# Choice of scratch slots for the last four attention heads' probability planes in the MLA branch

A Trainium2 kernel in Tile, reviewed for correctness before it was run.

## The reference

~~~python
import math
import jax, jax.numpy as jnp
from jax import lax
import numpy as np
D_MODEL = 2048
BATCH = 1
SEQ = 256
DEPTH = 1
CHUNK = 64
LEFT_CHUNKS = 8
BAND = (LEFT_CHUNKS + 1) * CHUNK
MEM_LEN = 256
A_HEADS = 16
A_HEAD_DIM = 64
A_WIDTH = A_HEADS * A_HEAD_DIM
MAX_REL = 128
B_HEADS = 16
QK_NOPE = 128
QK_ROPE = 64
V_HEAD = 128
Q_LORA = 512
KV_LORA = 512
ROPE_THETA = 10000.0
B_WIDTH = B_HEADS * V_HEAD
Q_BLOCK = 128
X_HEADS = 4
X_HEAD_DIM = D_MODEL // X_HEADS
D_FF = 5504
N_BRANCH = 2
IN_SPLITS = (A_WIDTH, 2 * A_WIDTH, 3 * A_WIDTH, 3 * A_WIDTH + Q_LORA,
             3 * A_WIDTH + Q_LORA + KV_LORA + QK_ROPE)
IN_COLS = 3 * A_WIDTH + Q_LORA + KV_LORA + QK_ROPE + N_BRANCH * D_MODEL
ALPHA = (2.0 * DEPTH) ** 0.25
BETA = (8.0 * DEPTH) ** -0.25
LN_EPS = 1e-5
RMS_EPS = 1e-6
NEG_INF = -1e30
kernel_name = 'hybrid_chunked_mla_macaron_deepnorm'
def layer_norm(x, g, b):
    xf = x.astype(jnp.float32)
    mu = xf.mean(-1, keepdims=True)
    var = jnp.square(xf - mu).mean(-1, keepdims=True)
    y = (xf - mu) * lax.rsqrt(var + LN_EPS) * g.astype(jnp.float32) + b.astype(jnp.float32)
    return y.astype(x.dtype)
def rms_norm(x, g):
    xf = x.astype(jnp.float32)
    y = xf * lax.rsqrt(jnp.square(xf).mean(-1, keepdims=True) + RMS_EPS) * g.astype(jnp.float32)
    return y.astype(x.dtype)
def swiglu_ffn(x, w_in, w_out):
    g, u = jnp.split(x @ w_in, 2, axis=-1)
    return (jax.nn.silu(g) * u) @ w_out
def rope_tables(seq_len, dim):
    inv = 1.0 / (ROPE_THETA ** (jnp.arange(0, dim, 2, dtype=jnp.float32) / dim))
    ang = jnp.arange(seq_len, dtype=jnp.float32)[:, None] * inv[None, :]
    return jnp.cos(ang)[:, None, :], jnp.sin(ang)[:, None, :]
def apply_rope(x, cos, sin):
    x1, x2 = jnp.split(x.astype(jnp.float32), 2, axis=-1)
    return jnp.concatenate([x1 * cos - x2 * sin, x2 * cos + x1 * sin], axis=-1).astype(x.dtype)
def chunked_relbias_attention(q, k, v, rel_bias):
    b, s, h, d = q.shape
    nc = s // CHUNK
    qc = q.reshape(b, nc, CHUNK, h, d)
    def band(t):
        tc = t.reshape(b, nc, CHUNK, h, d)
        tp = jnp.pad(tc, ((0, 0), (LEFT_CHUNKS, 0), (0, 0), (0, 0), (0, 0)))
        return jnp.concatenate([tp[:, j:j + nc] for j in range(LEFT_CHUNKS + 1)], axis=2)
    kb, vb = band(k), band(v)
    scores = jnp.einsum('bcqhd,bckhd->bchqk', qc, kb).astype(jnp.float32) / math.sqrt(d)
    qi = jnp.arange(CHUNK)[:, None]
    kj = jnp.arange(BAND)[None, :]
    dist = LEFT_CHUNKS * CHUNK + qi - kj
    idx = jnp.clip(dist, -MAX_REL, MAX_REL) + MAX_REL
    bias = rel_bias.astype(jnp.float32)[:, idx]
    key_chunk = jnp.arange(nc)[:, None] - LEFT_CHUNKS + kj // CHUNK
    valid = key_chunk >= 0
    scores = jnp.where(valid[None, :, None, None, :], scores + bias[None, None], NEG_INF)
    p = jax.nn.softmax(scores, axis=-1).astype(v.dtype)
    o = jnp.einsum('bchqk,bckhd->bcqhd', p, vb)
    return o.reshape(b, s, h * d)
def mla_attention(q_lat, kv_lat, q_a_norm, w_q_b, kv_a_norm, w_kv_b, cos, sin):
    b, s, _ = q_lat.shape
    c_q = rms_norm(q_lat, q_a_norm)
    q = (c_q @ w_q_b).reshape(b, s, B_HEADS, QK_NOPE + QK_ROPE)
    q_nope, q_pe = jnp.split(q, [QK_NOPE], axis=-1)
    q = jnp.concatenate([q_nope, apply_rope(q_pe, cos, sin)], axis=-1)
    c_kv, k_pe = jnp.split(kv_lat, [KV_LORA], axis=-1)
    c_kv = rms_norm(c_kv, kv_a_norm)
    kv = (c_kv @ w_kv_b).reshape(b, s, B_HEADS, QK_NOPE + V_HEAD)
    k_nope, v = jnp.split(kv, [QK_NOPE], axis=-1)
    k_pe = apply_rope(k_pe[:, :, None, :], cos, sin)
    k = jnp.concatenate([k_nope, jnp.broadcast_to(k_pe, (b, s, B_HEADS, QK_ROPE))], axis=-1)
    scale = (QK_NOPE + QK_ROPE) ** -0.5
    nb = s // Q_BLOCK
    q_blocks = jnp.moveaxis(q.reshape(b, nb, Q_BLOCK, B_HEADS, QK_NOPE + QK_ROPE), 1, 0)
    key_chunk = jnp.arange(s) // CHUNK
    def block(args):
        qb, start = args
        sc = jnp.einsum('bqhd,bkhd->bhqk', qb, k).astype(jnp.float32) * scale
        q_chunk = (start + jnp.arange(Q_BLOCK)) // CHUNK
        allowed = key_chunk[None, :] <= q_chunk[:, None]
        sc = jnp.where(allowed[None, None], sc, NEG_INF)
        p = jax.nn.softmax(sc, axis=-1).astype(v.dtype)
        return jnp.einsum('bhqk,bkhd->bqhd', p, v)
    starts = jnp.arange(nb, dtype=jnp.int32) * Q_BLOCK
    o = lax.map(block, (q_blocks, starts))
    return jnp.moveaxis(o, 0, 1).reshape(b, s, B_WIDTH)
def hybrid_mixer(u, w_in, gate_bias, rel_bias, q_a_norm, w_q_b, kv_a_norm, w_kv_b,
                 w_o_a, w_o_b, w_out, cos, sin):
    b, s, _ = u.shape
    proj = u @ w_in
    qa, ka, va, q_lat, kv_lat, gates = jnp.split(proj, list(IN_SPLITS), axis=-1)
    shp = (b, s, A_HEADS, A_HEAD_DIM)
    y_a = chunked_relbias_attention(qa.reshape(shp), ka.reshape(shp), va.reshape(shp), rel_bias) @ w_o_a
    y_b = mla_attention(q_lat, kv_lat, q_a_norm, w_q_b, kv_a_norm, w_kv_b, cos, sin) @ w_o_b
    g = jax.nn.sigmoid((gates + gate_bias).astype(jnp.float32)).astype(u.dtype)
    g_a, g_b = jnp.split(g, 2, axis=-1)
    return (g_a * y_a + g_b * y_b) @ w_out
def memory_cross_attention(h, mem, mem_ln_g, mem_ln_b, w_xq, w_xkv, w_xo):
    b, s, _ = h.shape
    m_len = mem.shape[1]
    m = layer_norm(mem, mem_ln_g, mem_ln_b)
    q = (h @ w_xq).reshape(b, s, X_HEADS, X_HEAD_DIM)
    kv = (m @ w_xkv).reshape(b, m_len, 2, X_HEADS, X_HEAD_DIM)
    k, v = kv[:, :, 0], kv[:, :, 1]
    sc = jnp.einsum('bqhd,bkhd->bhqk', q, k).astype(jnp.float32) / math.sqrt(X_HEAD_DIM)
    p = jax.nn.softmax(sc, axis=-1).astype(v.dtype)
    o = jnp.einsum('bhqk,bkhd->bqhd', p, v).reshape(b, s, D_MODEL)
    return o @ w_xo
def setup_inputs(seed: int = 0) -> dict:
    key = jax.random.key(seed)
    ks = iter(jax.random.split(key, 40))
    def nrm(shape, scale):
        return jax.random.normal(next(ks), shape, jnp.float32) * scale
    def gain(shape):
        return 1.0 + nrm(shape, 0.02)
    L, D = DEPTH, D_MODEL
    x = nrm((BATCH, SEQ, D), 1.0)
    mem = nrm((BATCH, MEM_LEN, D), 1.0)
    ffn1_w_in = nrm((L, D, 2 * D_FF), D ** -0.5)
    ffn1_w_out = nrm((L, D_FF, D), BETA * D_FF ** -0.5)
    ln_ffn1_g = gain((L, D))
    ln_ffn1_b = nrm((L, D), 0.02)
    w_in = jnp.concatenate([
        nrm((L, D, 2 * A_WIDTH), D ** -0.5),
        nrm((L, D, A_WIDTH), BETA * D ** -0.5),
        nrm((L, D, Q_LORA + KV_LORA + QK_ROPE), D ** -0.5),
        nrm((L, D, N_BRANCH * D), D ** -0.5),
    ], axis=-1)
    gate_bias = nrm((L, N_BRANCH * D), 0.02)
    rel_bias = nrm((L, A_HEADS, 2 * MAX_REL + 1), 0.3)
    q_a_norm = gain((L, Q_LORA))
    w_q_b = nrm((L, Q_LORA, B_HEADS * (QK_NOPE + QK_ROPE)), Q_LORA ** -0.5)
    kv_a_norm = gain((L, KV_LORA))
    kv_scale = jnp.concatenate([jnp.ones((QK_NOPE,), jnp.float32), jnp.full((V_HEAD,), BETA, jnp.float32)])
    w_kv_b = (nrm((L, KV_LORA, B_HEADS, QK_NOPE + V_HEAD), KV_LORA ** -0.5) * kv_scale
              ).reshape(L, KV_LORA, B_HEADS * (QK_NOPE + V_HEAD))
    w_o_a = nrm((L, A_WIDTH, D), BETA * A_WIDTH ** -0.5)
    w_o_b = nrm((L, B_WIDTH, D), BETA * B_WIDTH ** -0.5)
    w_out = nrm((L, D, D), BETA * D ** -0.5)
    ln_mix_g = gain((L, D))
    ln_mix_b = nrm((L, D), 0.02)
    mem_ln_g = gain((L, D))
    mem_ln_b = nrm((L, D), 0.02)
    w_xq = nrm((L, D, D), D ** -0.5)
    xkv_scale = jnp.array([1.0, BETA], jnp.float32)[:, None, None]
    w_xkv = (nrm((L, D, 2, X_HEADS, X_HEAD_DIM), D ** -0.5) * xkv_scale).reshape(L, D, 2 * D)
    w_xo = nrm((L, D, D), BETA * D ** -0.5)
    ln_x_g = gain((L, D))
    ln_x_b = nrm((L, D), 0.02)
    ffn2_w_in = nrm((L, D, 2 * D_FF), D ** -0.5)
    ffn2_w_out = nrm((L, D_FF, D), BETA * D_FF ** -0.5)
    ln_ffn2_g = gain((L, D))
    ln_ffn2_b = nrm((L, D), 0.02)
    return {'x': x, 'mem': mem,
            'ffn1_w_in': ffn1_w_in, 'ffn1_w_out': ffn1_w_out, 'ln_ffn1_g': ln_ffn1_g, 'ln_ffn1_b': ln_ffn1_b,
            'w_in': w_in, 'gate_bias': gate_bias, 'rel_bias': rel_bias,
            'q_a_norm': q_a_norm, 'w_q_b': w_q_b, 'kv_a_norm': kv_a_norm, 'w_kv_b': w_kv_b,
            'w_o_a': w_o_a, 'w_o_b': w_o_b, 'w_out': w_out, 'ln_mix_g': ln_mix_g, 'ln_mix_b': ln_mix_b,
            'mem_ln_g': mem_ln_g, 'mem_ln_b': mem_ln_b, 'w_xq': w_xq, 'w_xkv': w_xkv, 'w_xo': w_xo,
            'ln_x_g': ln_x_g, 'ln_x_b': ln_x_b,
            'ffn2_w_in': ffn2_w_in, 'ffn2_w_out': ffn2_w_out, 'ln_ffn2_g': ln_ffn2_g, 'ln_ffn2_b': ln_ffn2_b}
def reference(x, mem, ffn1_w_in, ffn1_w_out, ln_ffn1_g, ln_ffn1_b,
              w_in, gate_bias, rel_bias, q_a_norm, w_q_b, kv_a_norm, w_kv_b,
              w_o_a, w_o_b, w_out, ln_mix_g, ln_mix_b,
              mem_ln_g, mem_ln_b, w_xq, w_xkv, w_xo, ln_x_g, ln_x_b,
              ffn2_w_in, ffn2_w_out, ln_ffn2_g, ln_ffn2_b):
    cos, sin = rope_tables(x.shape[1], QK_ROPE)
    h = x
    for l in range(DEPTH):
        h = layer_norm(ALPHA * h + 0.5 * swiglu_ffn(h, ffn1_w_in[l], ffn1_w_out[l]), ln_ffn1_g[l], ln_ffn1_b[l])
        mix = hybrid_mixer(h, w_in[l], gate_bias[l], rel_bias[l], q_a_norm[l], w_q_b[l], kv_a_norm[l],
                           w_kv_b[l], w_o_a[l], w_o_b[l], w_out[l], cos, sin)
        h = layer_norm(ALPHA * h + mix, ln_mix_g[l], ln_mix_b[l])
        xa = memory_cross_attention(h, mem, mem_ln_g[l], mem_ln_b[l], w_xq[l], w_xkv[l], w_xo[l])
        h = layer_norm(ALPHA * h + xa, ln_x_g[l], ln_x_b[l])
        h = layer_norm(ALPHA * h + 0.5 * swiglu_ffn(h, ffn2_w_in[l], ffn2_w_out[l]), ln_ffn2_g[l], ln_ffn2_b[l])
    return h
_drawn_inputs = setup_inputs
def setup_inputs(seed=0):
    import zlib
    import numpy as np
    out = dict(_drawn_inputs(seed))
    spreads = {}
    factors = {'ln_ffn1_g': 2.826,
     'ln_ffn1_b': 2.689,
     'gate_bias': 8.0,
     'rel_bias': 8.0,
     'q_a_norm': 8.0,
     'w_q_b': 4.834,
     'kv_a_norm': 8.0,
     'w_kv_b': 3.293,
     'w_o_a': 3.795,
     'w_o_b': 3.805,
     'w_out': 2.71,
     'ln_mix_g': 2.884,
     'ln_mix_b': 2.84,
     'mem_ln_g': 8.0,
     'mem_ln_b': 30.789,
     'ln_x_g': 2.864,
     'ln_x_b': 2.792,
     'ln_ffn2_g': 7.638,
     'ln_ffn2_b': 7.952}
    for name, (base, spread) in spreads.items():
        noise = np.random.default_rng([zlib.crc32(name.encode()), seed]).standard_normal(out[name].shape)
        drawn = base * np.exp(spread * noise) if base else spread * noise
        out[name] = __import__('jax').numpy.asarray(drawn.astype(out[name].dtype))
    for name, factor in factors.items():
        out[name] = (out[name] * factor).astype(out[name].dtype)
    return out
~~~

## The kernel before

This version produced NaN or inf:

~~~text
NonfiniteError: T0_1240_8146 has 1 nan elements, 0.0030517578125%
~~~

Parts that the change does not touch are left out, as marked.

~~~python
import math
from contextlib import ExitStack, nullcontext
import concourse.bass as bass
import concourse.tile as tile
from concourse import mybir
from concourse.masks import make_identity
from concourse._compat import with_exitstack
F32 = mybir.dt.float32
F32R = mybir.dt.float32r
I32 = mybir.dt.int32
U16 = mybir.dt.uint16
AF = mybir.ActivationFunctionType
ALU = mybir.AluOpType
AX = mybir.AxisListType
PSUM = bass.MemoryType.PSUM
P = 128
S = 256
D = 2048
KT = D // P
D_FF = 5504
NF = D_FF // P
NG = D_FF // 512
F_SPLIT = (24, 19)
SUMS_IN = {2: ("X0", 0), 4: ("X0", 1), 6: None}
AT_FIRST = 4, 6
SUMS_OUT = ({3: ("X1", 0), 5: ("X1", 1), 7: ("X0", 0), 9: ("X0", 1)},
            {3: ("X1", 0), 5: ("X1", 1), 7: ("X0", 0)})
SUMS_YB = {4: ("T0", 0), 6: ("T0", 1), 2: None}
AT_YB = (2, 4, 6), (4, 6)
SUMS_XV = {4: ("H5", 0), 6: ("H5", 1), 2: None}
SUMS_XO = {2: None, 4: ("H2", 0), 6: ("H2", 1)}
AT_XV = (4, 6), (2, 4, 6)
SUM_HOME = ("X2", "X3"),
A_HEADS, A_DIM = 16, 64
B_HEADS, NOPE, ROPE, V_DIM = 16, 128, 64, 128
X_HEADS, X_DIM = 4, 512
LORA = 512
MAX_REL = 128
ALPHA = 2.0 ** 0.25
LN_EPS = 1e-5
RMS_EPS = 1e-6
NEG = -1e30
MAGIC = 0x5F3759DF
UNITS = 2
SOON, NEAR, LATE = 400, 100, -400
WARM = 9
HEADS = ("H4", "H5", "X2", "X3")
PASSES = ((0, 0), (0, 1), (1, 0))
VEC = {}
# ... lines 50 to 57 left out
N_VEC = _n
GB = ["ln_ffn1", "ln_mix", "ln_x", "ln_ffn2"]
# ... lines 60 to 72 left out
class Kernel:
    def __init__(self, ctx, tc, t, out):
        self.tc, self.nc, self.t, self.out = tc, tc.nc, t, out
        def pool(name, bufs=1, **kw):
            return ctx.enter_context(tc.tile_pool(name=name, bufs=bufs, **kw))
# ... lines 78 to 94 left out
    def block(self, tag, shape=(P, 8, S), dt=F32):
        return self.blocks.tile(list(shape), dt, tag=tag, name=self.name(tag))
    def act(self, tags):
        return Act([self.block(g, (P, 4, 2, S), F32R) for g in tags])
    def w2(self, shape=(P, 512), dt=F32):
        return self.work.tile(list(shape), dt, tag="w2", bufs=6, name=self.name("w2"))
    def w1(self, shape=(P, S), dt=F32):
        return self.work.tile(list(shape), dt, tag="w1", bufs=6, name=self.name("w1"))
    def sm(self, tag, n, dt=F32, bufs=None):
        return self.small.tile([P, n], dt, tag=tag, name=self.name(tag), **({"bufs": bufs} if bufs else {}))
    def mm_tile(self):
        return self.ps_mm.tile([P, 512], F32, tag="mm", name=self.name("mm"))
    def at_tile(self):
        return self.ps_at.tile([P, 512], F32, tag="at", name=self.name("at"))
# ... lines 109 to 290 left out
    def ln_begin(self, n=4):
        return self.small.tile([P, 5, 6], F32, tag="bn", name=self.name("bn"))[:, :n, :]
# ... lines 293 to 357 left out
    def setup(self):
# ... lines 359 to 362 left out
        self.vecs = self.const.tile([P, N_VEC], F32, name="vecs")
        self.ident = self.const.tile([P, P], F32, name="ident")
        make_identity(nc, self.ident)
        self.mask = self.const.tile([P, 3 * P], F32, name="mask")
        nc.gpsimd.memset(self.mask, 0.0)
        self.mask_out(self.mask)
        self.krope = self.const.tile([P, 2, S], F32, name="krope")
        nc.gpsimd.memset(self.krope, 0.0)
        self.h = [self.res.tile([P, D], F32, tag=f"h{i}", name=f"h{i}") for i in range(2)]
# ... lines 372 to 428 left out
    def raw_tile(self):
        return self.wraw.tile([P, 2048], F32, tag="raw", name=self.name("raw"))
    def unit(self):
        return (self.whi.tile([P, 2048], F32R, tag="hi", name=self.name("hi")),
                self.wlo.tile([P, 2048], F32R, tag="lo", name=self.name("lo")))
# ... lines 434 to 699 left out
    def mixer(self, xT, st, steps):
        nc, t = self.nc, self.t
        SPANS = ((0, P), (P, 3 * P))
# ... lines 703 to 757 left out
                for k in range(2):
                    l = self.lat[:, tt, k, :]
                    nc.vector.tensor_tensor(l, lqs["add"][tt, k], lps[tt, k], ALU.add)
                    nc.scalar.activation(self.w2(), l, AF.Square, accum_out=v[:, 2 * tt + k:2 * tt + k + 1])
            nc.vector.tensor_scalar(v, v, 1.0 / LORA, RMS_EPS, ALU.mult, ALU.add)
            self.rsqrt(v, y, a)
            for tt in range(2):
                for k in range(2):
                    l, r = self.lat[:, tt, k, :], y[:, 2 * tt + k:2 * tt + k + 1]
                    if k:
                        nc.vector.tensor_scalar(l, l, r, None, ALU.mult)
                    else:
                        nc.scalar.mul(l, l, r)
        def lat_turn(k, b):
            def fn():
                if k + b == 0:
                    self.c = self.act(["X0", "X1"])
                ps = self.at_tile()
                for i in range(2):
                    j, p = 2 * b + i, ps[:, i * S:(i + 1) * S]
                    for tt in range(2):
                        nc.tensor.transpose(p[:, tt * P:(tt + 1) * P],
                                            self.lat[:, tt, k, j * P:(j + 1) * P], self.ident)
                    gain = self.vec(("q_a_norm", "kv_a_norm")[k], j)
                    hi, lo = (self.c.at(half, 4 * k + j) for half in (0, 1))
                    with self.prio(SOON):
                        nc.scalar.mul(hi, p, gain)
                        nc.vector.scalar_tensor_tensor(lo, p, gain, hi.bitcast(F32), ALU.mult, ALU.subtract)
            return fn
        self.pair_group(0, t["w_lat"][0], 512, KT, xT, SUMS_IN, fx, lps, lqs, None, SUM_HOME + ("H5",))
        self.add(lat_scale, prio=SOON)
        def swap(dst, src, q=nc.sync):
            for b in range(4):
                q.dma_start(dst[32 * b:32 * b + 32], src[32 * (b ^ 1):32 * (b ^ 1) + 32])
        def kpe(w):
            both = w[0].rearrange("p (k m) -> p k m", k=KT)
            with self.prio(SOON):
                nc.scalar.copy(both[:, :, 64:], w[1].rearrange("p (k m) -> p k m", k=KT)[:, :, 64:].bitcast(F32))
            rope = self.rotation()
            ps = self.at_tile()
            for kt in range(KT):
                nc.tensor.matmul(ps, both[:, kt, :], xT().both(kt), start=(kt == 0), stop=(kt == KT - 1))
            a, b = self.total(ps), self.w1()
            for j in range(2):
                nc.gpsimd.dma_start(b[64 * j:64 * j + 64], a[64 * (1 - j):64 * (1 - j) + 64])
            nc.vector.tensor_tensor(a, a, b, ALU.add)
            c = self.w1()
            swap(c, a, nc.gpsimd)
            nc.vector.tensor_tensor(a, a, rope[:, 0, :], ALU.mult)
            nc.vector.tensor_tensor(c, c, rope[:, 1, :], ALU.mult)
            for j in range(2):
                rows = slice(64 * j, 64 * j + 64)
                nc.vector.tensor_tensor(self.krope[rows, j, :], a[rows], c[rows], ALU.add)
        self.add(kpe, t["w_kpe"][0])
        qk, sc, pt = {}, {}, {}
        oA = {}
        def a_proj(i, side=((), ())):
            def one(k):
                def fn(w):
                    ps = self.mm_tile()
                    self.mm_wide(ps, w, xT())
                    qk[i, k] = self.total(ps)
                return fn
            for k in range(2):
                self.add(one(k), t["w_qk"][i, k])
                for f in side[k]:
                    self.add(f)
        def scores(parts, spans_q):
            ps = self.at_tile()
            for c0, tt, nk in spans_q:
                for j, (q, k) in enumerate(parts):
                    nc.tensor.matmul(ps[:, c0:c0 + nk], q[:, tt * P:(tt + 1) * P], k[:, :nk],
                                     start=(j == 0), stop=(j == len(parts) - 1))
            return ps
        CAUSAL = ((0, 0, P), (P, 1, S))
        rel = {}
        def load_rel(i):
            if i == 0:
                rel["t"] = self.block("X3", (P, 2, 2, 3 * P))
            if i < A_HEADS // 2:
                b = rel["t"][:, i % 2]
                nc.gpsimd.dma_start(b, t["bias"][2 * i:2 * i + 2].rearrange("j p k -> p j k"))
                for c in (64, 320):
                    nc.gpsimd.memset(b[0:64, :, c:c + 64], NEG)
        def a_scores(i):
            def fn():
                load_rel(i + 1)
                for j in range(2):
                    bias = rel["t"][:, i % 2, j, :]
                    rows = slice(64 * j, 64 * j + 64)
                    ps = scores([(qk[i, 0][rows], qk[i, 1][rows])], CAUSAL)
                    s = self.w2()
                    with self.prio(NEAR):
                        nc.vector.scalar_tensor_tensor(s[:, :3 * P], ps[:, :3 * P], 1.0 / math.sqrt(A_DIM), bias,
                                                       ALU.mult, ALU.add)
                        self.softmax(s, SPANS)
                    sc[i, j] = s
                for j in range(2 if i + 1 < NA else 0):
                    pt[i, j] = self.w2()
                    self.planes(sc[i, j], pt[i, j], 3 * P)
            self.add(fn)
        def a_send(i):
            def fn():
                for j in range(2):
                    with self.tc.issue_after(self.last_load.ins):
                        self.sent = self.send(sc[i, j], pt[i, j], 3 * P)
            return fn
        def a_join(i):
            return lambda: [self.join(sc.pop((i, j)), pt[i, j], 3 * P) for j in range(2)]
        def a_trans(i):
            def fn():
                for j in range(2):
                    pt[i, j] = self.transpose_p(sc.pop((i, j)), (0, P, 2 * P))
            return fn
        def pv(ps, v, pT):
            nc.tensor.matmul(ps[:, :S], v(0), pT[:, :S], start=True, stop=False)
            nc.tensor.matmul(ps[:, P:S], v(1), pT[:, S:S + P], start=False, stop=True)
        def a_out(i):
            def fn():
                if i == 0:
                    oA["t"] = self.act(["H5", "X2"])
                ps = self.at_tile()
                for j in range(2):
                    c = (2 * i + j) * A_DIM
                    pv(ps[64 * j:64 * j + 64], lambda kt: va["t"][:, kt, c:c + A_DIM], pt.pop((i, j)))
                self.split(ps[:, :S], oA["t"].at(0, i), oA["t"].at(1, i))
            return fn
        rope_items = []
        def rope_part(g):
            return (v[:, 4 * g:4 * g + 4, :] for v in (self.rt, self.sw))
        def rope_turn(rot, ks, g):
            for v, k in zip(rope_part(g), range(2)):
                if k in ks:
                    nc.vector.tensor_tensor(v, v, rot[:, k:k + 1, :].to_broadcast([P, 4, S]), ALU.mult)
        def rope_add(g):
            r, sw = rope_part(g)
            nc.vector.tensor_tensor(r, r, sw, ALU.add)
        for g in range(2):
            def fn(w, g=g):
                if g == 0:
                    self.rt = self.block("T0")
                    self.rot = self.rotation()
                for j in range(4):
                    ps = self.mm_tile()
                    self.mm_wide(ps, w, self.c, range(4), j * 512)
                    self.total(ps, self.rt[:, 4 * g + j, :])
            rope_items.append((fn, (t["w_qr"][g],), 0, 0))
        def rope_first():
            self.sw = self.block("T1")
            r, sw = rope_part(0)
            swap(sw, r)
            rope_turn(self.rot, (0, 1), 0)
            rope_add(0)
        rope_items.insert(1, (rope_first, (), 0, 0))
        def rope_table():
            r, sw = rope_part(1)
            swap(sw, r, nc.gpsimd)
            nc.gpsimd.dma_start(self.sw[:, :2, :], t["rope"])
        rope_late = {1: rope_table, 3: lambda: rope_turn(self.sw[:, :2, :], (0,), 1),
                     4: lambda: rope_turn(self.sw[:, :2, :], (1,), 1), 6: lambda: rope_add(1)}
        self.add(lambda: load_rel(0))
        a_proj(0)
        NA = A_HEADS // 2
        bq, bsc, bpt, bpl, bu, bv, oB, kept = {}, {}, {}, {}, {}, {}, {}, {}
        def b_proj(h):
            def vfn(w, g=h // 4):
                if g == 0:
                    bv["t"] = self.block("X3", (P, 2, 2, 512))
                for tt in range(2):
                    ps = self.mm_tile()
                    self.mm_tok(ps, tt, w, self.c, range(4, 8), True, True)
                    (nc.scalar.copy if tt else nc.vector.tensor_copy)(bv["t"][:, g % 2, tt, :], ps)
            if h % 4 == 0:
                self.add(vfn, t["w_v"][h // 4])
            def fn(w=None):
                if h % 2 == 0:
                    kept[h + 1] = w
                else:
                    w = kept.pop(h)
                for k in range(2):
                    ps = self.mm_tile()
                    c = h % 2 * 1024 + k * 512
                    self.mm_wide(ps, w, self.c, range(4 * k, 4 * k + 4), c)
                    bq[h, k] = self.total(ps)
            self.add(fn, *(() if h % 2 else (t["w_nope"][h // 2],)), held=h % 2)
        def b_scores(h, held):
            def fn():
                ps = scores([(bq.pop((h, 0)), bq.pop((h, 1))),
                             (self.rt[:, h // 2, :], self.krope[:, h % 2, :])], CAUSAL)
                s = self.w2()
                with self.prio(NEAR):
                    nc.vector.scalar_tensor_tensor(s[:, :3 * P], ps[:, :3 * P], float((NOPE + ROPE) ** -0.5),
                                                   self.mask, ALU.mult, ALU.add)
                    self.softmax(s, SPANS)
                bsc[h] = s
            self.add(fn, held=held)
        def b_planes(h):
            def fn():
                if h in (0, 8):
                    bu["t"] = self.block(("H4", "T1")[h // 8], (P, 4, 512))
                u = self.rt.rearrange("p (a b) s -> p a (b s)", b=2)[:, h % 3, :] if h > 11 else bu["t"][:, h % 4, :]
                bpl[h] = self.planes(bsc[h], u, 3 * P)
                bpt[h] = u
            return fn
        def b_send(h):
            def fn():
                with self.tc.issue_after(self.last_load.ins):
                    self.sent = self.send(bsc[h], bpt[h], 3 * P)
            return fn
        def b_join(h):
            return lambda: self.join(bsc.pop(h), bpt[h], 3 * P, bpl[min(h + 2, B_HEADS - 1)])
        def b_out(h):
            def fn():
                if h == 0:
                    oB["t"] = Act([])
                if h % 4 == 0:
                    oB["t"].blocks += self.act([("T2", "T3", "H4", "T1")[h // 4]]).blocks
                ps = self.at_tile()
                pv(ps, lambda kt: bv["t"][:, h // 4 % 2, kt, h % 4 * P:h % 4 * P + P], bpt.pop(h))
                self.split(ps[:, :S], oB["t"].at(0, h), oB["t"].at(1, h))
            return fn
        for i in range(NA):
            side = [lat_turn(i, 0)] if i < 2 else [], [lat_turn(i, 1)] if i < 2 else []
            if i > 1:
                side[0].extend(f(i - 2) for f in (a_send, a_join, a_out))
            if i + 1 < NA:
                a_proj(i + 1, side)
            else:
                self.items += rope_items[:2]
                for f in side[0]:
                    self.add(f)
                self.items += rope_items[2:]
            a_scores(i)
        b_proj(0)
        for f in (a_send, a_join, a_out):
            self.add(f(NA - 2), held=1)
        b_proj(1)
        for h in range(B_HEADS):
            held = int(h % 2 and h + 2 < B_HEADS)
            b_scores(h, held)
            self.add(b_planes(h), held=held) if h else self.add(a_trans(NA - 1))
            if h > 0:
                self.add(b_send(h - 1), held=held)
            if h > 2:
                self.add(b_join(h - 3), held=held)
            if h + 2 < B_HEADS:
                b_proj(h + 2)
            held = int(h % 2 == 0 and h + 2 < B_HEADS)
            if h == 0:
                self.add(a_out(NA - 1), held=1)
                self.add(b_planes(0), held=1)
            if h > 2 and h + 1 < B_HEADS:
                self.add(b_out(h - 3), held=held)
            if h in rope_late:
                self.add(lambda f=rope_late[h]: self.behind(f), held=held)
            if h in (2, 5, 8, 11):
                self.add(lambda q=h // 3: self.gb_apply(0, self.h, (q,)), held=held, prio=LATE)
        n = B_HEADS - 1
        ends = {1: [b_out(n - 3), b_send(n), b_join(n - 2), b_out(n - 2)],
                2: [b_join(n - 1), b_out(n - 1)], 3: [b_join(n), b_out(n)]}
        mix, fb = Act([]), {}
        def out_a(g):
            ps = {}
            def done():
                for n in range(2):
                    for tt in range(2):
                        v = gates[2 * g + n][:, tt, 0, :]
                        nc.vector.tensor_tensor(v, v, ps[tt, n], ALU.mult)
            self.pair_group(g, t["w_o_a"][g], 512, 8, lambda: oA["t"], (), None, ps, {})
            self.add(done)
        def out_b(g):
            ps, qs = {}, {}
            def done():
                for n in range(2):
                    v = gates[2 * g + n]
                    for tt in range(2):
                        s = qs["add"][tt, n]
                        nc.vector.tensor_tensor(s, s, ps[tt, n], ALU.add)
                        nc.vector.tensor_tensor(v[:, tt, 1, :], v[:, tt, 1, :], s, ALU.mult)
                    nc.vector.tensor_tensor(v[:, :, 1, :], v[:, :, 1, :], v[:, :, 0, :], ALU.add)
                    if g == 0 or n:
                        for tt in range(2):
                            self.planes(v[:, tt, 1, :], v[:, tt, 0, :], 512)
            def send(n):
                def fn():
                    for tt in range(2):
                        v = gates[2 * g + n][:, tt]
                        with self.tc.issue_after(self.last_load.ins):
                            self.sent = self.send(v[:, 1, :], v[:, 0, :], 512)
                return fn
            def turn(n, sent=True):
                def fn():
                    mix.blocks += self.act([("X0", "X1", "T0", "X3")[2 * g + n]]).blocks
                    for tt in range(2):
                        v = gates[2 * g + n][:, tt]
                        if sent:
                            self.join(v[:, 1, :], v[:, 0, :], 512)
                            p = v[:, 0, :]
                        else:
                            p = self.group_tile(g)
                            for j in range(4):
                                nc.tensor.transpose(p[:, j * P:(j + 1) * P], v[:, 1, j * P:(j + 1) * P], self.ident)
                        hi, lo = (mix.blk(a, 8 * g + 4 * n, 4)[:, :, tt * P:(tt + 1) * P] for a in (0, 1))
                        self.split(p.rearrange("p (j q) -> p j q", j=4), hi, lo)
                return fn
            self.pair_group(g, t["w_o_b"][g], 512, KT, lambda: oB["t"], AT_YB[g], fb, ps, qs, None,
                            (("H5", "X2"), "X3"))
            self.add(done, prio=SOON)
            if g:
                return {2: [turn(0, False)], 3: [send(1)], 5: [turn(1)]}
            return {2: [send(0)], 4: [send(1)], 5: [turn(0)], 6: [turn(1)]}
        main = self.collect(lambda: out_a(0))
        self.weave(main, ends, prio=0)
        out_a(1)
        for c in (2, 4, 6):
            self.add(self.forms_step(fb, SUMS_YB, c, lambda: oB["t"]))
        side = out_b(0)
        last = {}
        main = self.collect(lambda: last.update(out_b(1)))
        self.weave(main, side, prio=0)
        def out():
            for g in range(2):
                self.out_pair(g, t["w_out"][g], g, KT, lambda: mix, (), None, True, st)
        side = self.mem_norm()
        for i, fs in last.items():
            side.setdefault(i, []).extend(fs)
        self.weave(self.collect(out), side, prio=0)
    def mem_norm(self):
        nc, t = self.nc, self.t
        e = self.mem = {}
        def load():
            e["m"] = [self.block(f"T{1 + tt}", (P, D)) for tt in range(2)]
            e["raw"] = [self.block(g) for g in ("T3", "H4")]
            for j in range(2):
                nc.gpsimd.dma_start(e["m"][j], t["mem"][j])
            for j in range(2):
                nc.gpsimd.dma_start(e["raw"][j], t["memT"][:, 8 * j:8 * j + 8, :])
        def stat():
            e["diag"] = self.w2((P, 4, P))
            e["ones"] = self.w1((P, P))
            nc.gpsimd.memset(e["ones"], 1.0)
            for tt in range(2):
                st = self.ln_begin()
                with self.tc.issue_after(self.last_lo.ins):
                    for n in range(4):
                        self.ln_piece(st, e["m"][tt], n)
                kept = self.chain
                mean, r, _ = self.ln_scale(st)
                self.chain = kept
                for k, v in enumerate((mean, r)):
                    nc.vector.tensor_scalar(e["diag"][:, 2 * k + tt, :], self.ident, v, None, ALU.mult)
            e["mT"] = self.act(["H0", "H1", "H2", "H3"])
        def spread():
            ps = self.at_tile()
            for j in range(4):
                nc.tensor.matmul(ps[:, j * P:(j + 1) * P], e["ones"], e["diag"][:, j, :], start=True, stop=True)
            e["mr"] = self.w2((P, 2, 1, S))
            nc.scalar.copy(e["mr"].rearrange("p a o s -> p (a o s)"), ps)
        def quarter(q):
            def fn():
                v = e["raw"][q // 2][:, q % 2 * 4:q % 2 * 4 + 4, :]
                for k, op in enumerate((ALU.subtract, ALU.mult)):
                    nc.vector.tensor_tensor(v, v, e["mr"][:, k].to_broadcast([P, 4, S]), op)
                for j in range(4):
                    kt = 4 * q + j
                    nc.scalar.activation(v[:, j, :], v[:, j, :], AF.Identity,
                                         bias=self.vec("mem_ln_b", kt), scale=self.vec("mem_ln_g", kt))
                self.split(v, e["mT"].blk(0, 4 * q, 4), e["mT"].blk(1, 4 * q, 4))
            return fn
        return {0: [load], 3: [stat], 6: [spread], 7: [quarter(0)], 9: [quarter(1)], 11: [quarter(2)], 13: [quarter(3)]}
    def mem_kv(self, st, steps):
        nc, t, e = self.nc, self.t, self.mem
        def key(j):
            def fn(w):
                if j == 0:
                    e["k"] = Act([])
                if j % 4 == 0:
                    e["k"].blocks += self.act([HEADS[j // 4]]).blocks
                ps = self.mm_tile()
                self.mm_wide(ps, w, e["mT"])
                self.split(self.total(ps), e["k"].at(0, j), e["k"].at(1, j))
            self.add(fn, t["w_xk"][j])
        fx, x = {}, lambda: e["mT"]
        def val(g):
            ps, qs = {}, {}
            def done():
                if g == 0:
                    e["v"] = [self.block(f"X{tt}", (P, D)) for tt in range(2)]
                for (tt, a), s in qs["add"].items():
                    c = (2 * g + a) * 512
                    nc.vector.tensor_tensor(e["v"][tt][:, c:c + 512], s, ps[tt, a], ALU.add)
            self.pair_group(g, t["w_xv"][g], 512, KT, x, AT_XV[g], fx, ps, qs)
            self.add(done)
        def all_items():
            for j in range(4):
                key(j)
            for g in range(2):
                val(g)
            for j in range(4, KT):
                key(j)
        a, b = steps(0), steps(1)
# ... lines 1159 to 1311 left out
def _layout(i):
# ... lines 1313 to 1368 left out
    r["rope"] = np.stack([np.tile(cos, (4, 1)), np.tile(np.concatenate([-sin, sin], 0), (2, 1))], 1).astype(np.float32)
    return {k: np.ascontiguousarray(v) for k, v in r.items()}
def kernel(**inputs):
# ... lines 1372 to 1376 left out
    t = {
        k: nc.dram_tensor(k, v.shape, mybir.dt.from_np(v.dtype), kind="ExternalInput").ap()
        for k, v in arrays.items()
    }
    out = nc.dram_tensor("out", (1, S, D), F32, kind="ExternalOutput").ap()
# ... lines 1382 to 1386 left out
~~~

## The change

The MLA branch keeps each head's softmax probabilities in a 512-column scratch slot while they are cut into planes, sent through a transposing transfer, joined and multiplied with V. Heads 0 to 11 rotate through four slots of a dedicated block. Heads 12 to 15 borrow the rotated-query block `self.rt`, because the `T1` block must be given up for the branch output. The change makes these last heads rotate through all four slots of `self.rt`, with the same modulus as the other heads.

~~~diff
--- before.py
+++ after.py
@@ -954,9 +954,9 @@
         def b_planes(h):
             def fn():
                 if h in (0, 8):
                     bu["t"] = self.block(("H4", "T1")[h // 8], (P, 4, 512))
-                u = self.rt.rearrange("p (a b) s -> p a (b s)", b=2)[:, h % 3, :] if h > 11 else bu["t"][:, h % 4, :]
+                u = self.rt.rearrange("p (a b) s -> p a (b s)", b=2)[:, h % 4, :] if h > 11 else bu["t"][:, h % 4, :]
                 bpl[h] = self.planes(bsc[h], u, 3 * P)
                 bpt[h] = u
             return fn
         def b_send(h):
~~~

## The check

The check is the build for the chip, then a run in the instruction-level simulator with its race detector on. The run must end, and the outputs must be finite and agree with the reference within bounds. The ways it can end:

A. it passes
B. a data race: two accesses to the same memory (SBUF, PSUM or DRAM) that nothing orders, a PSUM bank conflict among them
C. a semaphore race: a wait that different increments can meet, or an increment or clear that is not ordered with a wait and can change what the wait sees
D. deadlock or hang: instructions wait on each other for ever, whether the build finds the cycle, the simulator stops, or the run times out
E. NaN or inf turns up in an output or on the way
F. wrong values: finite, but they differ from the reference by more than the check allows
G. a read of memory that was never written or still holds another tile's data, or an access out of bounds
H. the build refuses the kernel: no space, an operand or instruction that the hardware rules do not allow, or a check of the builder such as low-precision accumulation
I. the chip stops the program with an error

## The review, before the run

**Slot lifetime, the riskiest point.** `b_planes(h)` fills `u` in iteration h. `b_send(h)` reads it in iteration h+1, and `b_join(h)` rewrites it in iteration h+3. `b_out(h)` reads it at the end of iteration h+3, or in `ends` for the last heads. Planes for h+3 are therefore traced before the join of h, so four slots must be live at once.

With `h % 3`, heads 12 and 15 share slot 0. In iteration 15 the order is `b_planes(15)`, `b_send(14)`, `b_join(12)`. The join of head 12 overwrites the planes of head 15 before `b_send(15)` in `ends[1]` moves them. Float words are then taken for 16-bit planes, and reassembled words can hold NaN patterns. A lone NaN in a T0 tile fits this: `self.rt` is the T0 block, and a NaN that came through `pv` would spread over all value dimensions of a query. The exact writer is inferred, because `planes`, `send` and `join` are not shown.

With `h % 4`, heads 12, 13, 14 and 15 take slots 0, 1, 2 and 3. No two share a slot.

**Does slot 3 still hold live queries?** The rearrange with `b=2` makes slot a cover rows 2a and 2a+1 of `self.rt`, so slot 3 is rows 6 and 7. `b_scores` reads `self.rt[:, h // 2, :]`: row 6 for heads 12 and 13, row 7 for heads 14 and 15. Of the `b_planes` calls, only `b_planes(15)` writes slot 3. It is added after `b_scores(15)`, and its input is the softmax of those scores. Tile also records the write-after-read against the matmuls. No later scores exist.

**Slots 0 to 2.** Rows 0 to 5 are last read by `b_scores(11)`, before `b_planes(12)`. The last rope write to rows 4 to 7 is `rope_add(1)` at h=6.

**Bounds and layout.** Index 3 is inside the `[P, 4, 512]` view. Each slot is 2 KiB per partition, so alignment is the same as for slots 0 to 2. The planes cover `3 * P` = 384 columns, and `pv` reads `:S` and `S:S + P`, also 384. The stale last 128 columns of a slot are not read by `pv`.

**Other blocks.** H4 carries heads 0 to 7. Head 4 reuses slot 0 after `b_out(0)` at the end of iteration 3, and `b_out(7)` runs in iteration 10, before `b_out(8)` takes H4 for output in iteration 11. T1 holds `self.sw` until h=6 and planes from h=8. `b_out(11)` in iteration 14 ends that use before `b_out(12)` claims T1.

**Release of T0.** `ends` finishes `b_out(15)` at step 3 of the `out_a(0)` weave. The `SUMS_YB` forms and the later `mix` block that use T0 are added afterwards. The slot choice does not change this order.

**Deadlock.** The new write waits only on scores it already depends on. The old wait on head 12's transfer disappears. `b_join(h)` uses `bpl[min(h + 2, B_HEADS - 1)]`; joins 13, 14 and 15 use `bpl[15]`, set in iteration 15 before they are traced. `w2` has six buffers, and the four in-flight `bsc` tiles are unchanged.

**PSUM.** `pv` starts on `ps[:, :S]` and accumulates on `ps[:, P:S]` inside one group. By the Trainium skill's page "PSUM — Partial Sum Buffer", a start clears the written-bits of the bank in the quadrants it writes and a later non-start matmul adds where they are set, so this pair is sound. It is untouched.

**Numerics.** Heads 12 to 15 now use the same arithmetic and reuse distance as earlier heads. The remaining doubt is code downstream of the old failure, such as `mem_kv` and the second FFN, which the earlier run may not have reached.

The place that deserves least trust is slot 3 against the row 7 reads; the order of `b_scores(15)` and `b_planes(15)` closes it.

Chances: A 0.87, B 0.02, C 0.01, D 0.02, E 0.03, F 0.03, G 0.01, H 0.01, I 0.00.

Forecast: A.

## The result

The version gave wrong values.

~~~text
output 0 (1, 256, 2048): relative error 8.058e-01 (under 2e-2 is asked for); farthest at (0, 180, 1268): -19.45062255859375 for 12.531420707702637
~~~

## The repair

A later version passed the same check. Against the failing version:

~~~diff
--- before.py
+++ after.py
@@ -914,26 +914,26 @@
             swap(sw, r, nc.gpsimd)
             nc.gpsimd.dma_start(self.sw[:, :2, :], t["rope"])
         rope_late = {1: rope_table, 3: lambda: rope_turn(self.sw[:, :2, :], (0,), 1),
                      4: lambda: rope_turn(self.sw[:, :2, :], (1,), 1), 6: lambda: rope_add(1)}
         self.add(lambda: load_rel(0))
         a_proj(0)
         NA = A_HEADS // 2
         bq, bsc, bpt, bpl, bu, bv, oB, kept = {}, {}, {}, {}, {}, {}, {}, {}
         def b_proj(h):
-            def vfn(w, g=h // 4):
+            def vfn(w, g=(h - 2) // 4 if h else 0):
                 if g == 0:
                     bv["t"] = self.block("X3", (P, 2, 2, 512))
                 for tt in range(2):
                     ps = self.mm_tile()
                     self.mm_tok(ps, tt, w, self.c, range(4, 8), True, True)
                     (nc.scalar.copy if tt else nc.vector.tensor_copy)(bv["t"][:, g % 2, tt, :], ps)
-            if h % 4 == 0:
+            if h == 0 or h % 4 == 2 and h > 2:
                 self.add(vfn, t["w_v"][h // 4])
             def fn(w=None):
                 if h % 2 == 0:
                     kept[h + 1] = w
                 else:
                     w = kept.pop(h)
                 for k in range(2):
                     ps = self.mm_tile()
                     c = h % 2 * 1024 + k * 512
~~~

## Which parts matter

Each of these was run through the same check:

- only the part of the repair at lines 923 to 923 (from `def vfn(w, g=h // 4):`) of the failing version: gave wrong values ("output 0 (1, 256, 2048): relative error 1.402e+00 (under 2e-2 is asked for); farthest at (0, 174, 21): 28.35468101501465 for -26.02300262451172")
- only the part of the repair at lines 930 to 930 (from `if h % 4 == 0:`) of the failing version: passed the check

## Why

The changed line is not where this failure comes from. The fault is in `b_proj`, which the change left alone: the value projection of a head group overwrites a slot that an earlier group still needs.

`bv["t"]` has two group slots. `vfn` for group g writes slot `g % 2`, and `b_out(h)` reads slot `h // 4 % 2`, column block `h % 4`. Group 2 therefore reuses group 0's slot, and group 3 reuses group 1's.

In the head loop, iteration h adds `b_proj(h + 2)` first and `b_out(h - 3)` later.

- **Iteration 6:** `b_proj(8)` meets `if h % 4 == 0:` and adds `vfn` with g = 2, which writes slot 0. Then comes `b_out(3)`, which reads slot 0, column block 3. That now holds the values of head 11.
- **Iteration 10:** `b_proj(12)` adds `vfn` with g = 3, which writes slot 1. Then comes `b_out(7)`, which reads slot 1, column block 3. That now holds the values of head 15.

The other heads are safe. `b_out(2)` runs in iteration 5, `b_out(6)` in iteration 9, and the new groups are first read in iteration 11 and in `ends`. So heads 3 and 7 multiply their own probabilities with another head's V.

Tile tracks dependencies in the order in which the code is traced. The read follows the write in that order, so it is ordered and no race is reported. It is the same tile and it is fully written, so no stale or unwritten read is reported either. The result is finite and wrong, as in the relative error of 8.058e-01.

The version before had the same `b_proj`, but its run stopped at a NaN. After the change from `h % 3` to `h % 4` the run reached the comparison, so that line removed the NaN report. How the NaN arose is not shown. A collision of heads 12 and 15 fits it.

**The repair.** The runs of parts decide. The new condition at line 930 alone passed: `if h == 0 or h % 4 == 2 and h > 2:`. The value projections now come with `b_proj(6)`, `b_proj(10)` and `b_proj(14)`, that is in iterations 4, 8 and 12.

- Group 2 is written in iteration 8, after `b_out(3)` in iteration 6 and before `b_out(8)` in iteration 11.
- Group 3 is written in iteration 12, after `b_out(7)` in iteration 10 and before `b_out(12)` in `ends`.
- Group 1 is written in iteration 4 and first read by `b_out(4)` in iteration 7.

This cures the order; it does not silence a check.

Line 923 is not needed. At h = 0, 6, 10 and 14, `h // 4` gives 0, 1, 2, 3, and so does `(h - 2) // 4 if h else 0`. Alone it makes things worse. At h = 4, 8 and 12 it yields 0, 1, 2, so the weights `w_v[1]`, `w_v[2]` and `w_v[3]` land in slots 0, 1 and 0, and h = 4 also takes a second X3 block. By that count every head reads another group's values, which agrees with the larger error of 1.402e+00.

The evidence does not settle how two wrong heads amount to exactly 0.8058. `add` and its `held` argument are not printed, so the count assumes that items run in the order in which they are added; the passing part-run supports that.

## On a chip

Yes: the chip would compute the same wrong values for heads 3 and 7, without an error. The overwrite stands before the read in program order, and the generated synchronisation enforces exactly that order. This rests on the code; no chip run is shown.

## The review in hindsight

The review's arithmetic for the changed slots holds, and the NaN did go away. The step that went wrong is "The remaining doubt is code downstream of the old failure, such as `mem_kv` and the second FFN, which the earlier run may not have reached." It treated everything before the NaN as settled. A run that stops at a NaN compares no output values, so the values of upstream code were just as unchecked.

The section "Other blocks" follows H4 and T1 but never `bv["t"]` in X3, the other rotating buffer that `b_out` passes to `pv`. The PSUM paragraph passes over it too, looking only at the accumulation flags.

The printed code was enough to find this, with items taken in the order in which they are added. `bv["t"][:, g % 2, tt, :]` gives two slots, `if h % 4 == 0:` places group 2 in `b_proj(8)`, and the loop adds `b_proj(h + 2)` before `b_out(h - 3)`. The review used that same iteration count for the planes. Applied to V, it puts the write for group 2 ahead of `b_out(3)` in iteration 6.

## What to carry to other kernels

When a change removes a NaN, treat all values as unchecked, including those computed before the place of the NaN. In a software pipeline, take every rotating buffer in turn and compare the iteration and position of each overwrite with the last read of the old contents. A scheduler that orders accesses by the traced order will faithfully order an overwrite before a late read, so no race or stale-read report can be expected for such an overwrite inside one tile.
